# A change to a kernel

A Trainium2 kernel in raw Bass for eight cores. Each change is traced through the code before it is run; then its result is given, and at the end why.

## The inputs

From the reference program:

~~~python
D_MODEL = 1024
BATCH = 4
SEQ = 4096
DEPTH = 4
DEC_BATCH = 8
DEC_SEQ = 32
PAST_LEN = 2048
CHUNK = 64
N_MIXERS = 4
EXPAND = 2
D_INNER = EXPAND * D_MODEL
MLP_BLOCK = 128
MLP_GROUPS = 8
MLP_GROUP_W = D_INNER // MLP_GROUPS
SCONV_W = 3
CCONV_W = 31
POOL_WINDOWS = (2, 4, 8, 16)
POOL_GROUPS = len(POOL_WINDOWS)
POOL_GROUP_W = D_INNER // POOL_GROUPS
POOL_HIST = max(POOL_WINDOWS) - 1
EPS = 1e-6
kernel_name = "hybrid_streaming_encoder_step"
def setup_inputs(seed: int = 0) -> dict:
    key = jax.random.key(seed)
    ks = jax.random.split(key, 32)
    f32 = jnp.float32
    D, E = D_MODEL, D_INNER
    def nrm(k, shape, scale=1.0):
        return jax.random.normal(k, shape, f32) * scale
    return {
        "x_prompt": nrm(ks[0], (BATCH, SEQ, D)),
        "x_sample": nrm(ks[1], (DEC_BATCH, DEC_SEQ, D)),
        "state_conv_b": nrm(ks[2], (DEC_BATCH, SCONV_W - 1, E)),
        "state_conv_c": nrm(ks[3], (DEC_BATCH, CCONV_W - 1, E), 0.5),
        "state_pool_d": nrm(ks[4], (DEC_BATCH, POOL_HIST, E)),
        "c_prompt": nrm(ks[5], (BATCH, D)),
        "c_sample": nrm(ks[6], (DEC_BATCH, D)),
        "w_ada": nrm(ks[7], (DEPTH, D, 3 * D), 0.5 * D ** -0.5),
        "b_ada": nrm(ks[8], (DEPTH, 3 * D), 0.02),
        "g_norm": 1.0 + nrm(ks[9], (DEPTH, D), 0.02),
        "w_in_a": nrm(ks[10], (D, 3 * E), D ** -0.5),
        "ln_a_g": 1.0 + nrm(ks[11], (E,), 0.02),
        "ln_a_b": nrm(ks[12], (E,), 0.02),
        "w_s_a": nrm(ks[13], (MLP_GROUPS, MLP_BLOCK, MLP_BLOCK), MLP_BLOCK ** -0.5),
        "b_s_a": 1.0 + nrm(ks[14], (MLP_GROUPS, MLP_BLOCK), 0.02),
        "w_out_a": nrm(ks[15], (E, D), E ** -0.5),
        "w_in_b": nrm(ks[16], (D, 4 * E), D ** -0.5),
        "w_conv_b": nrm(ks[17], (SCONV_W, E), SCONV_W ** -0.5),
        "w_out_b": nrm(ks[18], (E, D), E ** -0.5),
        "w_in_c": nrm(ks[19], (D, 3 * E), D ** -0.5),
        "w_conv_c": nrm(ks[20], (CCONV_W, E), CCONV_W ** -0.5),
        "b_conv_c": nrm(ks[21], (E,), 0.02),
        "ln_c_g": 1.0 + nrm(ks[22], (E,), 0.02),
        "ln_c_b": nrm(ks[23], (E,), 0.02),
        "w_out_c": nrm(ks[24], (E, D), E ** -0.5),
        "w_in_d": nrm(ks[25], (D, 2 * E), D ** -0.5),
        "w_pool_d": nrm(ks[26], (POOL_GROUPS, POOL_GROUP_W, POOL_GROUP_W), POOL_GROUP_W ** -0.5),
        "scale_pool_d": 1.0 + nrm(ks[27], (E,), 0.1),
        "w_out_d": nrm(ks[28], (E, D), E ** -0.5),
        "g_final": 1.0 + nrm(ks[29], (D,), 0.02),
    }
~~~

## The kernel

This version passes the check below. Parts that the changes do not touch are left out, as marked.

~~~python
import numpy as np
import concourse.bass as bass
import concourse.mybir as mybir
from concourse.bass_utils import run_bass_kernel_spmd
F32 = mybir.dt.float32
BF16 = mybir.dt.bfloat16
ALU = mybir.AluOpType
AF = mybir.ActivationFunctionType
AX = mybir.AxisListType.X
XY = mybir.AxisListType.XY
D = 1024
E = 2048
# ... lines 13 to 16 left out
NCOL = (HALO + NPA, NPA + 32)
# ... lines 18 to 22 left out
GW = 1120
# ... lines 24 to 40 left out
def v3(v, a):
    return v.rearrange("p (a b) -> p a b", a=a)
# ... lines 43 to 46 left out
        self.sem = nc.alloc_semaphore(name)
# ... lines 48 to 50 left out
    def tick(self, *key, by=1):
        self.n += by
        self.at[key] = self.n
        return by
    def __getitem__(self, key):
        return self.known.get(key if isinstance(key, tuple) else (key,), 1)
class Pair:
    def __init__(self, known):
        self.turn = 0
        self.slot = {}
# ... lines 61 to 63 left out
    def take(self, key):
        self.turn ^= 1
        self.slot[key] = self.turn
        before = self.held.get(self.turn)
        self.held[self.turn] = key
        return self.turn, before
    def of(self, key):
        return self.known["slot"].get(key, 0)
    def emptied(self, key, signals):
        name, value = self.known["out"].get(key, ("act", 1))
        return signals[name].sem, value
class Ring:
    def __init__(self, nc, known):
        self.sem = [nc.alloc_semaphore("ring_%d" % i) for i in range(NSLOT)]
# ... lines 78 to 83 left out
    def drop(self, spec, value):
        self.log.append(("drop", spec))
        self.left[spec] = value
    def layout(self):
        order = [s for what, s in self.log if what == "ask"]
        free, place, count, after, k = list(range(NSLOT)), {}, [0] * NSLOT, {}, 0
# ... lines 90 to 104 left out
    def slot(self, spec):
        return self.plan["place"].get(spec, (0, 16))[0]
# ... lines 107 to 112 left out
def build_program(known):
    nc = bass.Bass("TRN2", target_bir_lowering=False)
    def din(name, shape):
        return nc.dram_tensor(name, list(shape), F32, kind="ExternalInput").ap()
    def dout(name, shape):
        return nc.dram_tensor(name, list(shape), F32, kind="ExternalOutput").ap()
# ... lines 119 to 121 left out
    for l, nm, nt in ((0, "a", 24), (1, "b", 32), (2, "c", 24), (3, "d", 16)):
        w_dram["in%d" % l] = din("w_in_" + nm, [nt, 128, 2048])
    for l, nm in enumerate("abcd"):
        w_dram["out%d" % l] = din("w_out_" + nm, [8, 128, 2048])
    w_dram["pool"] = din("w_pool_d", [4, 128, 2048])
    w_dram["wT"] = din("w_pv_t", [8, 128, 2048])
    w_dram["wpv"] = nc.dram_tensor("w_fold", [8, 128, 2048], BF16).ap()
# ... lines 129 to 132 left out
    wrep_d = din("wrep", [128, 1024])
    ln_a_gb = din("ln_a_gb", [2, E])
    yp = dout("yp", [8, 128, 2048])
# ... lines 136 to 141 stand in the diff
        st_out[l] = (dout(nm + "_p", [128, 16 * HIST[l]]), dout(nm + "_s", [128, 16 * HIST[l]]))
    counts = known["counts"]
    pe = Signal(nc, "pe", counts)
# ... lines 145 to 148 left out
    ps = Pair(known["psum"])
    ring = Ring(nc, known["ring"])
    dma_sem = {}
    def landing(name):
        if name not in dma_sem:
            dma_sem[name] = nc.alloc_semaphore("in_" + name)
        return dma_sem[name]
# ... lines 156 to 183 left out
    sel = sb("sel", 128)
# ... lines 185 to 190 left out
    stat = sb("stat", 36)
# ... lines 192 to 198 left out
    neghalf = stat[:, 20:21]
    def tf(lo, n):
        assert lo + n <= TMPW
        return tmp[:, lo:lo + n]
# ... lines 203 to 205 left out
    PS = nc.alloc_psum_tensor("ps", [128, 4096], F32)[:, :]
    PSB = v3(PS, 8)
# ... lines 208 to 211 left out
    def ring_ap(spec):
        i = ring.slot(spec)
        return ringT[:, i * 2048:(i + 1) * 2048]
    def whole(g, sl, late=False):
        return PSB[:, 3 * sl:3 * sl + 3, 0:span(g, late)[1] // 3]
    def pieces(g, sl, late=False):
        W = span(g, late)[1] // 3
# ... lines 219 to 250 left out
    fx = stat[:, 0:16]
# ... lines 252 to 266 left out
    MEAN, RST, TT, FM, FV = 4544, 5632, (3456, 6720, 7808), 8896, 9280
    def geo2(g):
        NI = NCOL[g]
        NC = span(g, True)[1]
        WB = NC if g == 0 else NC + 30
        return NI, NC, NI - NC, NC // 2, WB // 2, WB // 2 + 12
# ... lines 273 to 295 left out
    def tensor(h):
# ... lines 297 to 301 left out
        def slot(key):
            sl, before = ps.take(key)
            if before is not None:
                h.wait_ge(*ps.emptied(before, signals))
            return sl
        def steps(sl, W, pairs_, first=True, last=True):
# ... lines 308 to 339 left out
        def norm_bc(g, l):
            W = norm_span(g, l)[2]
# ... lines 342 to 382 left out
        def phase0(g):
# ... lines 384 to 459 left out
            def sample_stats():
                h.wait_ge(dve.sem, dve["mix", 1, 2, 3])
                h.wait_ge(act.sem, act["ssq"])
                h.matmul(PSB[:, 7, 0:2], lhsT=qsum, rhs=stat[:, SO:SO + 2], start=True, stop=True).then_inc(pe.sem, pe.tick("sst"))
# ... lines 464 to 505 left out
        def phase1(g):
            for it in range(8):
# ... lines 508 to 512 left out
                for ci in range(2):
                    c = 2 * it + ci
                    for j, nm in enumerate(("cg", "hv", "z1", "bg")):
                        if c or j > 1:
                            w = weights(specs[j]) if ci == 0 else ring_ap(specs[j])
                            inproj((nm, g, c), g, v3(w, 8), ci)
                for sp, nm in zip(specs, ("cg", "hv", "z1", "bg")):
                    ring.drop(sp, pe.at[nm, g, 2 * it + 1])
                ada_hook(1, g, it)
        def fold(q, k):
# ... lines 523 to 529 left out
            sl = slot(("fold", q, k))
# ... lines 531 to 539 left out
                                       start=(cc == 0), stop=(cc == 3))
            ins.then_inc(pe.sem, pe.tick("fold", q, k))
            if k == 3:
                for sp in wspec + ospec:
# ... lines 544 to 550 stand in the diff
                R = v3(tb(RBUF[ci], 4480), 8)
                wd = conv_taps(ci).rearrange("p (j b m) -> p j b m", j=8, b=4)
                h.wait_ge(dve.sem, dve["wd", g, c])
                h.wait_ge(landing("shift_sp%d" % ci), 96 * (8 * g + c // 2 + 1))
# ... lines 555 to 557 left out
                        for j in range(4):
                            ins = h.matmul(PSB[32 * j:32 * j + 32, 3 * sl + bk_, at:at + n], lhsT=wd[:, 4 * hf + j, b, :],
                                           rhs=R[:, 4 * hf + j, 4 * b + m0:4 * b + m0 + n], start=(b == 0 and at == 0), stop=(b == 3), skip_group_check=True)
                ins.then_inc(pe.sem, pe.tick("cv", g, c))
# ... lines 562 to 568 stand in the diff
            def ztile(c):
                spec = ("in2", 16 + c // 2, g)
                w = v3(weights(spec) if c % 2 == 0 else ring_ap(spec), 8)
# ... lines 572 to 584 stand in the diff
                    ring.ask(sp)
                if i == 0:
                    inproj_pair(2, [("ag", g, 0), ("a", g, 0)], g, [(specs[1], 0), (specs[0], 0)])
                else:
                    for nm, sp in (("ag", specs[1]), ("a", specs[0])):
                        w = weights(sp) if i % 2 == 0 else ring_ap(sp)
                        inproj((nm, g, i), g, v3(w, 8), i % 2)
                if i % 2 == 1:
                    for sp, nm in zip(specs, ("a", "ag")):
                        ring.drop(sp, pe.at[nm, g, i])
# ... lines 595 to 609 left out
            sums(13)
            fold(qa, 3)
            sums(14)
# ... lines 613 to 622 stand in the diff
                    ztile(c + 4)
                    ada_hook(2, g, c + 4)
                    if c + 4 in (7, 9, 11):
                        fold(qb, (c - 1) // 2)
        def phase3(g):
            for j, c in enumerate(CORDER3):
# ... lines 629 to 633 left out
                else:
                    for nm, sp in (("pv", specs[0]), ("z3", specs[1])):
                        w = weights(sp) if j % 2 == 0 else ring_ap(sp)
                        inproj((nm, g, c), g, v3(w, 8), c % 2, late=True)
                if j % 2 == 1:
                    for sp, nm in zip(specs, ("pv", "z3")):
                        ring.drop(sp, pe.at[nm, g, c])
# ... lines 641 to 654 left out
        def out_phase(l, g):
            W = span(g, l > 1)[1] // 3
# ... lines 657 to 677 left out
            for d in range(8):
                if d >= 2:
                    w = v3(weights(specs[d]), 16)
                    sl = slot(("o", l, g, d))
# ... lines 682 to 686 left out
        def last_out():
# ... lines 688 to 721 left out
            def bc(q):
                h.wait_ge(act.sem, act["lroot", q])
                h.wait_ge(dve.sem, dve["lapp", q - 1, 7] if q else dve["var", 0, 4])
                h.matmul(PSB[:, 6, 0:WL], lhsT=sel, rhs=bd_l, start=True, stop=True).then_inc(pe.sem, pe.tick("lbc", q))
# ... lines 726 to 755 left out
    def scalar(h):
        def warm(fn, key):
            h.activation(out=stat[:, 22:23], in_=neghalf, func=fn).then_inc(act.sem, act.tick("warm", key))
# ... lines 759 to 761 left out
        def root(g, l):
            q96 = tf(QD, norm_span(g, l)[2])[0:96, :]
            h.wait_ge(dve.sem, dve["rec", g, l])
            h.activation(out=q96, in_=q96, func=AF.Sqrt).then_inc(act.sem, act.tick("root", g, l))
        def bc_out(g, l):
            _, n, W = norm_span(g, l)
            sl = ps.of(("nbc", g, l))
            h.wait_ge(pe.sem, pe["nbc", g, l])
            h.activation(out=v3(tf(RB, n), 3), in_=PSB[:, 3 * sl:3 * sl + 3, 0:W], func=AF.Copy).then_inc(act.sem, act.tick("bc", g, l))
            ps.out[("nbc", g, l)] = ("act", act.n)
        def ada_out(l, part, scr):
            h.wait_ge(pe.sem, pe["ada", l, part])
            h.activation(out=tf(scr, 256), in_=PSB[:, 6, 0:256], func=AF.Copy).then_inc(act.sem, act.tick("ada", l, part))
# ... lines 775 to 778 left out
        def phase0(g):
            for c in range(16):
                sl = ps.of(("u", g, c))
# ... lines 782 to 788 left out
            def front(bi):
                so = (bi % 2) * 10
                b0 = first_bank if bi == 0 else 0
                for hf in range(2):
# ... lines 793 to 800 left out
                    h.activation(out=gv, in_=PS[:, b0 * 512 + hf * 1024:b0 * 512 + (hf + 1) * 1024], func=AF.Gelu,
                                 accum_out=stat[:, so + hf:so + hf + 1]).then_inc(act.sem, act.tick("vg", g, bi, hf))
# ... lines 803 to 805 left out
                    h.activation(out=tb(JK, 1024), in_=gv, func=AF.Square,
                                 accum_out=stat[:, so + 2 + hf * 6:so + 3 + hf * 6]).then_inc(act.sem, act.tick("vsq", g, bi, hf))
                    if bi == nb - 1 and hf == 0:
                        scale_w(bi - 1)
            def scale_w(bi):
# ... lines 811 to 813 left out
                h.activation(out=wr, in_=W32, func=AF.Copy, scale=stat[:, (bi % 2) * 10 + 6:(bi % 2) * 10 + 7]).then_inc(act.sem, act.tick("wr", g, bi))
            def sample_front():
                h.wait_ge(pe.sem, pe["sv"])
                h.activation(out=gvs, in_=PSB[:, 2, :], func=AF.Gelu, accum_out=stat[:, SO:SO + 1]).then_inc(act.sem, act.tick("sg"))
                h.wait_ge(act.sem, act.n)
                h.activation(out=tb(JK, 512), in_=gvs, func=AF.Square, accum_out=stat[:, SO + 1:SO + 2]).then_inc(act.sem, act.tick("ssq"))
            def sample_scale():
                h.wait_ge(landing("wss"), 64)
                h.wait_ge(pool.sem, pool["rsS"])
                h.activation(out=wrs, in_=w32s, func=AF.Copy, scale=stat[:, SO + 6:SO + 7]).then_inc(act.sem, act.tick("wrs"))
# ... lines 824 to 833 left out
            for c in range(16):
                z, nz = zt0(g, c)
                sl = ps.of(("z0", g, c))
# ... lines 837 to 847 left out
        def phase1(g):
            NC = NCOL[g]
            for c in range(16):
                CG = cut1(c)[0]
                sl = ps.of(("cg", g, c))
# ... lines 853 to 855 left out
                h.activation(out=v3(tf(CG, NC), 3), in_=whole(g, sl), func=AF.Copy).then_inc(act.sem, act.tick("cg", g, c))
                ps.out[("cg", g, c)] = ("act", act.n)
                sl = ps.of(("z1", g, c))
                h.wait_ge(pe.sem, pe["z1", g, c])
                h.activation(out=v3(ysT[:, c, 0:NC], 3), in_=whole(g, sl), func=AF.Silu).then_inc(act.sem, act.tick("z1", g, c))
                ps.out[("z1", g, c)] = ("act", act.n)
                if c % 2:
# ... lines 863 to 869 stand in the diff
                    h.wait_ge(dve.sem, dve["glu" if g else "gl", g, c - 1])
                h.wait_ge(pe.sem, pe["ag", g, c])
                h.activation(out=v3(tf(SIG, NI), 3), in_=whole(g, sl), func=AF.Sigmoid).then_inc(act.sem, act.tick("sig", g, c))
                ps.out[("ag", g, c)] = ("act", act.n)
            def square2(c):
# ... lines 875 to 878 left out
                h.activation(out=tb(SQ, NC), in_=ysT[:, c, 0:NC], func=AF.Square).then_inc(act.sem, act.tick("sq2", g, c))
            def conv_out(c):
                ci = c % 2
                sl = ps.of(("cv", g, c))
# ... lines 883 to 892 left out
            def z_out(c):
                sl = ps.of(("z2", g, c))
                if c >= 6:
                    h.wait_ge(dve.sem, dve["ys", 2, g, c - 6])
# ... lines 897 to 907 stand in the diff
                h.activation(out=ysT[:, c, 0:NC].rearrange("p (m r) -> p r m", r=2), in_=v3(t, 2), func=AF.Silu,
                             scale=prmT[:, c, 4:5], bias=prmT[:, c, 5:6]).then_inc(act.sem, act.tick("n2", g, c))
            def fold_out(q, k):
                sl = ps.of(("fold", q, k))
                h.wait_ge(pe.sem, pe["fold", q, k])
                for hf in range(2):
                    o = v3(ring_ap(("fold", 2 * q + hf)), 8)[:, 2 * k:2 * k + 2, :]
                    h.activation(out=o, in_=PSB[:, 3 * sl:3 * sl + 2, 256 * hf:256 * hf + 256], func=AF.Copy).then_inc(act.sem, act.tick("fold", q, k, hf))
# ... lines 916 to 930 left out
            z_out(1)
            conv_out(15)
            square2(14)
# ... lines 934 to 945 stand in the diff
            for c in range(2, 16):
                if c + 4 < 16:
                    z_out(c + 4)
# ... lines 949 to 952 left out
        def phase3(g):
            NC = span(g, True)[1]
            wd = H3 + (NC if g == 0 else NC + H3)
            for j, c in enumerate(CORDER3):
# ... lines 957 to 961 left out
                if g == 1:
                    h.activation(out=pv[:, 0:H3], in_=outP[3][:, c, :], func=AF.Copy).then_inc(act.sem, act.tick("hist", c))
                    h.activation(out=pv[:, H3 + NPA:2 * H3 + NPA], in_=stT[:, c, HS[3]:HS[3] + H3], func=AF.Copy).then_inc(act.sem, act.tick("hist", c, 1))
                sl = ps.of(("pv", g, c))
                h.wait_ge(pe.sem, pe["pv", g, c])
                for src, cc, n, nb, smp in pieces(g, sl, True):
                    h.activation(out=shp(pv[:, H3 + cc + smp * H3:H3 + cc + smp * H3 + n], nb), in_=src, func=AF.Copy).then_inc(act.sem, act.tick("pv", g, c))
                ps.out[("pv", g, c)] = ("act", act.n)
                sl = ps.of(("z3", g, c))
                h.wait_ge(pe.sem, pe["z3", g, c])
                h.activation(out=v3(ysT[:, c, 0:NC], 3), in_=whole(g, sl, True), func=AF.Silu).then_inc(act.sem, act.tick("ys3z", g, c))
                ps.out[("z3", g, c)] = ("act", act.n)
                if j % 2:
                    ada_hook(3, g, j // 2)
                    if g == 1 and j // 2 in (2, 4):
                        p = j // 2 // 2 - 1
                        h.wait_ge(pe.sem, pe["rows", p])
                        h.activation(out=pooled[:, 256 * p:256 * p + 256], in_=PSB[:, 6 + p, 0:256], func=AF.Copy).then_inc(act.sem, act.tick("rows", p))
# ... lines 980 to 989 left out
        def last_out():
            for d in range(8):
                square(0, 4, d)
            for u in range(28):
# ... lines 994 to 999 left out
                if u >= 10 and (u - 10) % 8 == 0:
                    q = (u - 10) // 8
                    h.wait_ge(dve.sem, dve["lspread", q])
                    h.activation(out=bd_l, in_=bd_l, func=AF.Sqrt).then_inc(act.sem, act.tick("lroot", q))
# ... lines 1004 to 1017 left out
        h.activation(out=rs_f, in_=PS[:, 0:1024], func=AF.Copy, scale=32.0).then_inc(act.sem, act.tick("rsf"))
        h.activation(out=rss_f, in_=PSB[:, 2, 0:256], func=AF.Copy, scale=32.0).then_inc(act.sem, act.tick("rssf"))
# ... lines 1020 to 1030 left out
    def vector(h):
        def rec(g, l):
            W = norm_span(g, l)[2]
# ... lines 1034 to 1038 left out
        def scale(g, l, d):
            c0, n, _ = norm_span(g, l)
            h.tensor_tensor(out=hT[:, d, c0:c0 + n], in0=xt[g][:, d, c0:c0 + n], in1=tf(RB, n), op=ALU.mult).then_inc(dve.sem, dve.tick("hs", g, l, d))
        def modulate(g, l, d):
# ... lines 1043 to 1045 left out
            for a, b, sq_ in [(c0, c0 + n, 0)] if g == 0 else [(0, NPA, 0), (NPA, NPA + 32, 1)]:
                h.tensor_scalar(out=hT[:, d, a:b], in0=hT[:, d, a:b], scalar1=gs[:, d, sq_:sq_ + 1], scalar2=mv[:, d, sq_:sq_ + 1],
                                op0=ALU.mult, op1=ALU.add).then_inc(dve.sem, dve.tick("h", g, l, d))
        def ada_add(l, part):
            mv = modv(l)
            src = PSB[:, 7, 0:256].rearrange("p (b q r) -> p q b r", b=2, q=4)
            h.wait_ge(pe.sem, pe["adat", l, part])
            for sq_ in range(2):
                h.tensor_tensor(out=mv[:, 8 * part:8 * part + 8, sq_].rearrange("p (q b) -> p q b", q=4), in0=src[:, :, :, sq_],
                                in1=badaT[:, 8 * part:8 * part + 8, l].rearrange("p (q b) -> p q b", q=4), op=ALU.add).then_inc(dve.sem, dve.tick("mod", l, part))
                if part == 1:
                    h.wait_ge(dve.sem, dve.n)
                    h.scalar_tensor_tensor(out=gsv(l)[:, :, sq_], in0=mv[:, 8:16, sq_], scalar=1.0, in1=gnT[:, :, l],
                                           op0=ALU.add, op1=ALU.mult).then_inc(dve.sem, dve.tick("gs", l))
# ... lines 1060 to 1063 left out
        def mix_bias():
# ... lines 1065 to 1067 left out
            mk = stat[:, 24:36]
# ... lines 1069 to 1076 left out
            def split(src, a, b, key):
                h.wait_ge(dve.sem, dve.n)
                h.tensor_copy(out=a, in_=src).then_inc(dve.sem, dve.tick("hi", key))
                h.wait_ge(dve.sem, dve.n)
                h.tensor_tensor(out=b, in0=src, in1=a, op=ALU.subtract).then_inc(dve.sem, dve.tick("lo", key))
            def rows(out, mh, ml, n, first, key):
                h.wait_ge(dve.sem, dve.n)
                if first:
                    h.tensor_scalar_mul(out=out, in0=hi[:, 0:n], scalar1=mc(mh)).then_inc(dve.sem, dve.tick("row", key, mh))
                else:
                    h.scalar_tensor_tensor(out=out, in0=hi[:, 0:n], scalar=mc(mh), in1=out, op0=ALU.mult, op1=ALU.add).then_inc(dve.sem, dve.tick("row", key, mh))
                h.wait_ge(dve.sem, dve.n)
                h.scalar_tensor_tensor(out=out, in0=lo[:, 0:n], scalar=mc(ml), in1=out, op0=ALU.mult, op1=ALU.add).then_inc(dve.sem, dve.tick("row", key, ml))
# ... lines 1090 to 1097 left out
            for i in range(4):
# ... lines 1099 to 1101 left out
                else:
                    h.scalar_tensor_tensor(out=oL, in0=big4[:, :, i, :], scalar=mc(8 + i), in1=oL, op0=ALU.mult, op1=ALU.add).then_inc(
# ... lines 1104 to 1121 left out
        def phase0(g):
# ... lines 1123 to 1128 left out
            def row_stats(bi):
                so = (bi % 2) * 10
                st = lambda i: stat[:, so + i:so + i + 1]
                h.wait_ge(act.sem, act["vsq", g, bi, 1])
                h.tensor_scalar(out=st(3), in0=st(0), scalar1=st(1), scalar2=1.0 / E, op0=ALU.add, op1=ALU.mult).then_inc(dve.sem, dve.tick("st3", g, bi))
                h.tensor_scalar(out=st(8), in0=st(8), scalar1=st(2), scalar2=None, op0=ALU.add).then_inc(dve.sem, dve.tick("st8", g, bi))
                h.wait_ge(dve.sem, dve["st3", g, bi])
                h.tensor_scalar(out=st(4), in0=st(3), scalar1=st(3), scalar2=-EPS, op0=ALU.mult, op1=ALU.add).then_inc(dve.sem, dve.tick("st4", g, bi))
                h.wait_ge(dve.sem, dve.n)
                h.scalar_tensor_tensor(out=st(5), in0=st(8), scalar=1.0 / E, in1=st(4), op0=ALU.mult, op1=ALU.subtract).then_inc(dve.sem, dve.tick("st5", g, bi))
                if g == 0 and bi == 0:
                    h.wait_ge(landing("ln"), 16)
                for hf in range(2):
                    h.scalar_tensor_tensor(out=vn[:, hf * 1024:(hf + 1) * 1024], in0=gvh(bi, hf), scalar=st(3), in1=gbc[:, hf * 1024:(hf + 1) * 1024],
                                           op0=ALU.subtract, op1=ALU.mult).then_inc(dve.sem, dve.tick("vn", g, bi, hf))
            def gate_u(key, oc, no):
                for bk_ in range(4):
                    y = ysT[:, 4 * bk_:4 * bk_ + 4, oc:oc + no]
                    h.wait_ge(pe.sem, pe["mix", g, key, bk_] if key != "s" else pe["mix", 1, "s", 3])
                    h.tensor_tensor(out=y, in0=v3(PSB[:, 4 + bk_, :], 4)[:, :, 0:no], in1=y, op=ALU.mult).then_inc(dve.sem, dve.tick("mix", g, key, bk_))
            def back(bi):
                gate_u(bi, blocks[bi][1], blocks[bi][2])
            def sample_stats():
                st = lambda i: stat[:, SO + i:SO + i + 1]
                h.wait_ge(pe.sem, pe["sst"])
                h.tensor_scalar(out=st(3), in0=PSB[:, 7, 0:1], scalar1=1.0 / E, scalar2=None, op0=ALU.mult).then_inc(dve.sem, dve.tick("s3"))
                h.tensor_scalar(out=st(8), in0=PSB[:, 7, 1:2], scalar1=1.0 / E, scalar2=EPS, op0=ALU.mult, op1=ALU.add).then_inc(dve.sem, dve.tick("s8"))
                h.wait_ge(dve.sem, dve["s3"])
                h.tensor_scalar(out=st(4), in0=st(3), scalar1=st(3), scalar2=None, op0=ALU.mult).then_inc(dve.sem, dve.tick("s4"))
                h.wait_ge(dve.sem, dve.n)
                h.tensor_scalar(out=st(5), in0=st(8), scalar1=st(4), scalar2=None, op0=ALU.subtract).then_inc(dve.sem, dve.tick("s5"))
                for q in range(4):
                    r = slice(32 * q, 32 * q + 32)
                    h.scalar_tensor_tensor(out=vns[r, :], in0=gvs[r, :], scalar=stat[r, SO + 3:SO + 4], in1=gbc[r, 512 * q:512 * q + 512],
                                           op0=ALU.subtract, op1=ALU.mult).then_inc(dve.sem, dve.tick("vns", q))
            def vrows_work():
                h.wait_ge(pool.sem, pool["rsS"])
                h.tensor_scalar(out=gvs, in0=gvs, scalar1=stat[:, SO + 3:SO + 4], scalar2=stat[:, SO + 6:SO + 7],
                                op0=ALU.subtract, op1=ALU.mult).then_inc(dve.sem, dve.tick("vr0"))
                for q in range(4):
                    r = slice(32 * q, 32 * q + 32)
                    h.wait_ge(dve.sem, dve.n)
                    h.tensor_tensor(out=gvs[r, :], in0=gvs[r, :], in1=gbc[r, 512 * q:512 * q + 512], op=ALU.mult).then_inc(dve.sem, dve.tick("vr1", q))
# ... lines 1172 to 1186 left out
            for c in range(16):
# ... lines 1188 to 1191 left out
                h.tensor_tensor(out=ysT[:, c, 0:NCOL[g]], in0=ysT[:, c, 0:NCOL[g]], in1=z, op=ALU.mult).then_inc(dve.sem, dve.tick("ys", 0, g, c))
# ... lines 1193 to 1199 left out
        def phase1(g):
            NC = NCOL[g]
            H = 2
            wd = NC if g == 0 else NC + H
            for c in range(16):
# ... lines 1205 to 1211 left out
                sl = ps.of(("hv", g, c))
                h.wait_ge(act.sem, act["cg", g, c])
                h.wait_ge(pe.sem, pe["hv", g, c])
                for src, cc, n, nb, smp in pieces(g, sl):
                    h.tensor_tensor(out=shp(p[:, H + cc + smp * H:H + cc + smp * H + n], nb), in0=shp(tf(CG + cc, n), nb), in1=src,
                                    op=ALU.mult).then_inc(dve.sem, dve.tick("hv", g, c))
                ps.out[("hv", g, c)] = ("dve", dve.n)
                if g == 0:
# ... lines 1220 to 1224 left out
                    h.tensor_copy(out=outP[1][:, c, :], in_=p[:, NC:NC + H]).then_inc(dve.sem, dve.tick("pt", g, c))
                else:
                    h.wait_ge(dve.sem, dve.n)
                    h.tensor_copy(out=outP[1][:, c, :], in_=p[:, NPA:NPA + H]).then_inc(dve.sem, dve.tick("cb_p", c))
                    h.tensor_copy(out=outS[1][:, c, :], in_=p[:, NC + H:NC + 2 * H]).then_inc(dve.sem, dve.tick("cb_s", c))
                h.tensor_scalar_mul(out=a[:, 0:wd], in0=p[:, 2:2 + wd], scalar1=prmT[:, c, 2:3]).then_inc(dve.sem, dve.tick("t2", g, c))
                for k in (1, 0):
                    h.wait_ge(dve.sem, dve.n)
                    h.scalar_tensor_tensor(out=a[:, 0:wd], in0=p[:, k:k + wd], scalar=prmT[:, c, k:k + 1], in1=a[:, 0:wd],
                                           op0=ALU.mult, op1=ALU.add).then_inc(dve.sem, dve.tick("tap", g, c, k))
                sl = ps.of(("bg", g, c))
                h.wait_ge(pe.sem, pe["bg", g, c])
                h.wait_ge(dve.sem, dve.n)
                for src, cc, n, nb, smp in pieces(g, sl):
                    h.tensor_tensor(out=shp(tf(CG + cc, n), nb), in0=shp(a[:, cc + smp * H:cc + smp * H + n], nb), in1=src,
                                    op=ALU.mult).then_inc(dve.sem, dve.tick("bg", g, c))
                ps.out[("bg", g, c)] = ("dve", dve.n)
                h.wait_ge(act.sem, act["z1", g, c])
                h.wait_ge(dve.sem, dve.n)
                h.tensor_tensor(out=ysT[:, c, 0:NC], in0=ysT[:, c, 0:NC], in1=tf(CG, NC), op=ALU.mult).then_inc(dve.sem, dve.tick("ys", 1, g, c))
                if c % 2:
# ... lines 1246 to 1252 stand in the diff
            if g == 0:
                h.tensor_copy(out=hist3, in_=stT[:, :, HS[3]:HS[3] + 15]).then_inc(dve.sem, dve.tick("hist3"))
            def glu(c):
                ci = c % 2
                G = tb(GB[ci], GW)
# ... lines 1258 to 1266 left out
                sl = ps.of(("a", g, c))
                h.wait_ge(act.sem, act["sig", g, c])
                h.wait_ge(pe.sem, pe["a", g, c])
                for src, cc, n, nb, smp in pieces(g, sl):
                    h.tensor_tensor(out=even_odd(G, H + cc + smp * H, n, nb), in0=pairs(tf(SIG + cc, n), nb), in1=pairs(src, nb),
                                    op=ALU.mult).then_inc(dve.sem, dve.tick("gl", g, c))
# ... lines 1273 to 1278 left out
                else:
                    t = NPA - 2 * (NI // 3)
                    h.tensor_tensor(out=outP[2][:, c, :], in0=tf(SIG + NPA - H, H), in1=PSB[:, 3 * sl + 2, t - H:t], op=ALU.mult).then_inc(dve.sem, dve.tick("cc_p", c))
                    h.tensor_tensor(out=outS[2][:, c, :], in0=tf(SIG + NI - H, H), in1=PSB[:, 3 * sl + 2, NI // 3 - H:NI // 3], op=ALU.mult).then_inc(
                        dve.sem, dve.tick("glu", g, c))
                    ps.out[("a", g, c)] = ("dve", dve.n)
            def taps(c):
                ci = c % 2
                wd = conv_taps(ci).rearrange("p (a m r) -> p a m r", a=32, r=2)
                mk = bass.AP(dmask.tensor, dmask.offset, [list(dmask.ap[0]), [0, 32], [1, 16], [0, 2]])
                wt = wrepT[:, c, :]
                wt = bass.AP(wt.tensor, wt.offset, [list(wt.ap[0]), [2, 32], [0, 16], [1, 2]])
# ... lines 1291 to 1294 left out
                h.tensor_tensor(out=wd, in0=mk, in1=wt, op=ALU.mult).then_inc(dve.sem, dve.tick("wd", g, c))
            def fold_out(q, k, eng):
                sl = ps.of(("fold", q, k))
# ... lines 1298 to 1302 left out
                    for hf in range(2):
                        o = v3(ring_ap(("fold", 2 * q + hf)), 8)[:, 2 * k:2 * k + 2, :]
                        h.tensor_copy(out=o, in_=PSB[:, 3 * sl:3 * sl + 2, 256 * hf:256 * hf + 256]).then_inc(dve.sem, dve.tick("fold", q, k, hf))
                if k == 0:
# ... lines 1307 to 1334 stand in the diff
                y = ysT[:, c, 0:NC]
                h.wait_ge(act.sem, act["n2", g, c])
                h.tensor_tensor(out=y, in0=y, in1=tb(ZS[c % 6], NC), op=ALU.mult).then_inc(dve.sem, dve.tick("ys", 2, g, c))
            for i in range(16):
# ... lines 1339 to 1361 left out
        def phase3(g):
            NC = span(g, True)[1]
            HL = HALO - LATE
            wd = H3 + (NC if g == 0 else NC + H3)
# ... lines 1366 to 1372 left out
            for j, c in enumerate(CORDER3):
# ... lines 1374 to 1378 left out
                if g == 0:
                    h.tensor_scalar_mul(out=pv[:, HL:HL + H3], in0=pv[:, HL:HL + H3], scalar1=maskc[:, 0:1]).then_inc(dve.sem, dve.tick("pvm", c))
                    h.wait_ge(dve.sem, dve.n)
                    h.tensor_copy(out=outP[3][:, c, :], in_=pv[:, NC:NC + H3]).then_inc(dve.sem, dve.tick("pvt", c))
# ... lines 1383 to 1385 left out
                else:
                    h.tensor_tensor_scan(out=cur, data0=pv, data1=pad[:, PD - win:PD - win + wd], initial=0.0, op0=ALU.add, op1=ALU.subtract).then_inc(
                        dve.sem, dve.tick("sum", g, j))
                dl = tf(DL[j % 2], NC)
                h.wait_ge(dve.sem, dve.n)
                for a, n, sh in ([(0, NC, 0)] if g == 0 else [(0, NPA, 0), (NPA, 32, H3)]):
                    h.scalar_tensor_tensor(out=dl[:, a:a + n], in0=cur[:, H3 + a + sh:H3 + a + sh + n], scalar=1.0 / win,
                                           in1=pv[:, H3 + a + sh:H3 + a + sh + n], op0=ALU.mult, op1=ALU.subtract).then_inc(dve.sem, dve.tick("dl", g, j))
                if g == 0:
                    h.tensor_tensor(out=fx, in0=cur[:, H3 + HL:H3 + HL + 16], in1=invc[:, gq * 16:(gq + 1) * 16], op=ALU.mult).then_inc(dve.sem, dve.tick("fx", j))
                    h.wait_ge(dve.sem, dve.n)
                    h.tensor_tensor(out=dl[:, HL:HL + 16], in0=fx, in1=pv[:, H3 + HL:H3 + HL + 16], op=ALU.subtract).then_inc(dve.sem, dve.tick("dl", g, j))
# ... lines 1398 to 1401 left out
                h.scalar_tensor_tensor(out=ysT[:, c, 0:NC], in0=dl, scalar=prmT[:, c, 6:7], in1=ysT[:, c, 0:NC], op0=ALU.mult, op1=ALU.mult).then_inc(
                    dve.sem, dve.tick("ys", 3, g, c))
        def out_phase(l, g):
            gate = modv(l)
            xo, nc_ = span(g, l > 1)
            W = nc_ // 3
            gn, ln, lag = norm_of(l, g)
            plan = apply_plan(lag)
            if g == 1:
                h.tensor_tensor(out=gdiff, in0=gate[:, 16:24, 1], in1=gate[:, 16:24, 0], op=ALU.subtract).then_inc(dve.sem, dve.tick("gdiff", l))
            for d in range(8):
                x = xt[g]
                sl = ps.of(("o", l, g, d))
                xv = v3(x[:, d, xo:xo + nc_], 3)
                h.wait_ge(pe.sem, pe["o", l, g, d])
                h.scalar_tensor_tensor(out=xv, in0=PSB[:, 3 * sl:3 * sl + 3, 0:W], scalar=gate[:, 16 + d, 0:1], in1=xv,
                                       op0=ALU.mult, op1=ALU.add).then_inc(dve.sem, dve.tick("x", l, g, d))
                if g == 1:
                    xs = x[:, d, NPA:NPA + 32]
                    h.wait_ge(dve.sem, dve.n)
                    h.scalar_tensor_tensor(out=xs, in0=PSB[:, 3 * sl + 2, W - 32:W], scalar=gdiff[:, d:d + 1], in1=xs,
                                           op0=ALU.mult, op1=ALU.add).then_inc(dve.sem, dve.tick("x", l, g, d))
# ... lines 1424 to 1431 left out
        def last_out():
# ... lines 1433 to 1435 left out
            def residual(u):
# ... lines 1437 to 1439 left out
                for a, b, sq_ in ([(0, WL, 0)] if q < 2 else [(0, WL - 32, 0), (WL - 32, WL, 1)]):
                    xs = x[:, d, q * WL + a:q * WL + b]
                    h.scalar_tensor_tensor(out=xs, in0=PSB[:, bank, a:b], scalar=gate[:, 16 + d, sq_:sq_ + 1], in1=xs,
                                           op0=ALU.mult, op1=ALU.add).then_inc(dve.sem, dve.tick("res", u))
                ps.out[("l", u - u % 3)] = ("dve", dve.n)
            def rstd(q):
# ... lines 1446 to 1452 left out
                h.tensor_tensor(out=v3(bd_l, 4), in0=bass.AP(sd_l.tensor, sd_l.offset, [list(sd_l.ap[0]), [0, 4], [1, QL]]),
                                in1=bass.AP(mk_l.tensor, mk_l.offset, [list(mk_l.ap[0]), [1, 4], [0, QL]]), op=ALU.mult).then_inc(dve.sem, dve.tick("lspread", q))
            def apply(q, d):
                xs = x[:, d, q * WL:(q + 1) * WL]
                h.wait_ge(pe.sem, pe["lbc", q])
                h.scalar_tensor_tensor(out=xs, in0=xs, scalar=gfT[:, d:d + 1], in1=PSB[:, 6, 0:WL], op0=ALU.mult, op1=ALU.mult).then_inc(
                    dve.sem, dve.tick("lapp", q, d))
            def apply_a(d):
# ... lines 1461 to 1464 left out
                h.scalar_tensor_tensor(out=xs, in0=xs, scalar=gfT[:, d:d + 1], in1=tf(RB, n), op0=ALU.mult, op1=ALU.mult).then_inc(dve.sem, dve.tick("ya", d))
            for u in range(28):
                if u < 24:
# ... lines 1468 to 1471 left out
                    if u >= 10 and (u - 10) % 8 == 0:
                        rstd((u - 10) // 8)
# ... lines 1474 to 1484 left out
        h.memset(sel, 1.0 / 32).then_inc(dve.sem, dve.tick("sel"))
# ... lines 1486 to 1512 left out
    def gpsimd(h):
        def refill(spec, sig=None, value=None):
# ... lines 1515 to 1528 left out
        def phase0(g):
# ... lines 1530 to 1533 left out
            def rsqrt(bi):
                so = (bi % 2) * 10
                h.wait_ge(dve.sem, dve["st5", g, bi])
                h.tensor_tensor(out=stat[:, so + 6:so + 7], in0=stat[:, so + 5:so + 6], in1=neghalf, op=ALU.pow).then_inc(pool.sem, pool.tick("rs", g, bi))
            for bi in range(nb):
                if g == 1 and bi == 4:
                    h.wait_ge(dve.sem, dve["s5"])
                    h.tensor_tensor(out=stat[:, SO + 6:SO + 7], in0=stat[:, SO + 5:SO + 6], in1=neghalf, op=ALU.pow).then_inc(pool.sem, pool.tick("rsS"))
# ... lines 1542 to 1560 left out
        def fold_end(q):
# ... lines 1562 to 1564 left out
            for hf in range(2):
                for nxt in ring.after(ospec[hf]):
                    h.wait_ge(landing("folded%d" % hf), 16 * (4 - q))
                    i = ring.slot(nxt)
# ... lines 1569 to 1571 left out
        def phase2(g):
            NI, NC, CO, HC, WC, RW = geo2(g)
# ... lines 1574 to 1576 left out
            for i in range(16):
# ... lines 1578 to 1583 left out
                G = tb(GB[ci], GW)
# ... lines 1585 to 1587 left out
                for n in range(6, 16):
                    r, j = divmod(n, 8)
                    src = G[16 * j:16 * j + 16, r * GW // 2 + CO // 2:r * GW // 2 + CO // 2 + RW]
                    h.dma_start(out=R[64 * r:64 * r + 64, j, 0:RW], in_=bass.AP(src.tensor, src.offset, [list(src.ap[0]), [1, 4], [1, RW]])).then_inc(
# ... lines 1592 to 1627 left out
    def sync(h):
        def phase0(g):
            if g == 0:
# ... lines 1631 to 1634 left out
                h.wait_ge(dve.sem, dve["row", "sb", 4])
# ... lines 1636 to 1650 left out
        def spread_norm(gn, ln):
# ... lines 1652 to 1656 left out
            row = nrow_d[k, :, 0:W]
            h.dma_start(out=v3(tf(RB, n), 3), in_=bass.AP(row.tensor, row.offset, [[0, 128], [384, 3], [1, W]])).then_inc(landing("norm"), 16)
# ... lines 1659 to 1663 left out
        def phase2(g):
            NI, NC, CO, HC, WC, RW = geo2(g)
            def spread(i):
                ci = i % 2
                R = v3(tb(RBUF[ci], 4480), 8)
                G = tb(GB[ci], GW)
# ... lines 1670 to 1672 left out
                for j in range(6):
                    src = G[16 * j:16 * j + 16, CO // 2:CO // 2 + RW]
                    h.dma_start(out=R[0:64, j, 0:RW], in_=bass.AP(src.tensor, src.offset, [list(src.ap[0]), [1, 4], [1, RW]])).then_inc(
                        landing("shift_sp%d" % ci), 16)
            def gather(c):
                ci = c % 2
                Y = v3(tb(YB[ci], 2 * HC), 2)
# ... lines 1680 to 1685 stand in the diff
                    gather(i - 2)
            gather(14)
            qa, qb = FOLDS[g]
            gather(15)
# ... lines 1690 to 1695 stand in the diff
        def last_out():
            for u in range(24):
                if u >= 12 and (u - 12) % 8 < 4:
# ... lines 1699 to 1743 left out
    notes["psum"] = {"slot": ps.slot, "out": ps.out}
    notes["ring"] = ring.layout()
    return nc, notes
def kernel(**inp):
# ... lines 1748 to 1756 left out
    for nm in "bcd":
        shared["w_in_" + nm] = w_tiles(f("w_in_" + nm), 256)
    for nm in "abcd":
        shared["w_out_" + nm] = w_tiles(f("w_out_" + nm), 128)
# ... lines 1761 to 1802 left out
    blank = {"counts": {}, "psum": {"slot": {}, "out": {}}, "ring": {"place": {}, "after": {}, "left": {}}, "first_bank": {}, "bank": {}}
# ... lines 1804 to 1821 left out
~~~

## The check

Each version is built for the chip and then run in the instruction-level simulator with its race detector on. The run must end, and the outputs must be finite and agree with the reference within bounds. A version can fail by a data race, a semaphore race, a deadlock, NaN or inf, wrong values, a read of memory that it has not written, or a refusal by the build. The simulator fills memory that was never written with NaN and refuses most reads of bytes that still belong to an earlier tile.

## Change 1, to the kernel above

~~~diff
--- before.py
+++ after.py
@@ -136,6 +136,7 @@
     ysm = dout("ysm", [8, 128, 32])
     vrows = dout("vrows", [32, E])
     nrow_d = nc.dram_tensor("norm_rows", [8, 3, 384], F32).ap()
+    stat_d = nc.dram_tensor("stat_rows", [4, 4, 264], F32).ap()
     st_out = {}
     pd_o = dout("pd", [128, 512])
     for l, nm in ((1, "cb"), (2, "cc")):
@@ -544,7 +545,7 @@
                     ring.drop(sp, pe.n)
         def phase2(g):
             NI, NC, CO, HC, WC, RW = geo2(g)
-            W = NC // 3
+            W = NC // 4
             def conv(c):
                 ci = c % 2
                 sl = slot(("cv", g, c))
@@ -562,7 +563,7 @@
             def sums(c):
                 h.wait_ge(act.sem, act["sq2", g, c])
                 for src, b in ((ysT[:, c, 0:NC], 6), (tb(SQ, NC), 7)):
-                    for q in range(3):
+                    for q in range(4):
                         ins = h.matmul(PSB[32 * q:32 * q + 32, b, 0:W], lhsT=onesE, rhs=src[:, q * W:(q + 1) * W],
                                        start=(c == 0), stop=(c == 15), skip_group_check=True)
                 ins.then_inc(pe.sem, pe.tick("sum2", g, c))
@@ -572,13 +573,6 @@
                 inproj(("z2", g, c), g, w, c % 2, late=True)
                 if c % 2:
                     ring.drop(spec, pe.n)
-            def bcast(nm, src_o, sig, val):
-                sl = slot((nm, g))
-                h.wait_ge(sig.sem, val)
-                for q in range(3):
-                    ins = h.matmul(PSB[:, 3 * sl + q, 0:W], lhsT=sel[32 * q:32 * q + 32, :], rhs=tf(src_o, W)[32 * q:32 * q + 32, :],
-                                   start=True, stop=True)
-                ins.then_inc(pe.sem, pe.tick(nm, g))
             for i in range(16):
                 specs = [("in2", i // 2, g), ("in2", 8 + i // 2, g)]
                 for sp in specs:
@@ -613,10 +607,8 @@
             ztile(2)
             sums(15)
             ztile(3)
-            bcast("mean", FM, dve, dve["mean", g])
             ztile(4)
             fold(qb, 0)
-            bcast("rstd", FV, act, act["root2", g])
             ztile(5)
             for c in range(2, 16):
                 if c + 4 < 16:
@@ -863,7 +855,7 @@
                     ada_hook(1, g, c // 2)
         def phase2(g):
             NI, NC, CO, HC, WC, RW = geo2(g)
-            W = NC // 3
+            W = NC // 4
             def sigmoid(c):
                 sl = ps.of(("ag", g, c))
                 if c:
@@ -897,11 +889,6 @@
                 h.wait_ge(pe.sem, pe["z2", g, c])
                 h.activation(out=v3(tb(ZS[c % 6], NC), 3), in_=whole(g, sl, True), func=AF.Silu).then_inc(act.sem, act.tick("z2", g, c))
                 ps.out[("z2", g, c)] = ("act", act.n)
-            def bc2(nm, dst):
-                sl = ps.of((nm, g))
-                h.wait_ge(pe.sem, pe[nm, g])
-                h.activation(out=v3(tf(dst, NC), 3), in_=PSB[:, 3 * sl:3 * sl + 3, 0:W], func=AF.Copy).then_inc(act.sem, act.tick(nm, g))
-                ps.out[(nm, g)] = ("act", act.n)
             def norm_silu(c):
                 t = tf(TT[c % 3], NC)
                 h.wait_ge(dve.sem, dve["n2", g, c])
@@ -934,12 +921,10 @@
             square2(15)
             z_out(2)
             z_out(3)
-            bc2("mean", MEAN)
             h.wait_ge(dve.sem, dve["var", g])
-            h.activation(out=tf(FV, W)[0:96, :], in_=tf(FV, W)[0:96, :], func=AF.Sqrt).then_inc(act.sem, act.tick("root2", g))
+            h.activation(out=tf(FV, W), in_=tf(FV, W), func=AF.Sqrt).then_inc(act.sem, act.tick("root2", g))
             warm(AF.Silu, ("z2", g))
             z_out(4)
-            bc2("rstd", RST)
             norm_silu(0)
             z_out(5)
             norm_silu(1)
@@ -1246,7 +1231,7 @@
                     ada_hook(1, g, c // 2)
         def phase2(g):
             NI, NC, CO, HC, WC, RW = geo2(g)
-            W = NC // 3
+            W = NC // 4
             H = 30
             for q in range(2):
                 h.memset(tb(GB[q], GW), 0.0).then_inc(dve.sem, dve.tick("g0", g, q))
@@ -1307,28 +1292,28 @@
                     h.tensor_copy(out=stT[:, 4 * q:4 * q + 4, HS[3]:HS[3] + 15], in_=v3(PSB[:, 3 * sl + 2, 0:64], 4)[:, :, 0:15]).then_inc(dve.sem, dve.tick("sh3", q))
                 if eng == "dve":
                     ps.out[("fold", q, k)] = ("dve", dve.n)
-            m, v = tf(FM, W)[0:96, :], tf(FV, W)[0:96, :]
+            m, v = tf(FM, W), tf(FV, W)
             def variance():
                 h.wait_ge(pe.sem, pe["sum2", g, 15])
-                h.tensor_copy(out=m, in_=PSB[0:96, 6, 0:W]).then_inc(dve.sem, dve.tick("mean", g))
+                h.tensor_copy(out=m, in_=PSB[:, 6, 0:W]).then_inc(dve.sem, dve.tick("mean", g))
                 h.wait_ge(dve.sem, dve.n)
                 h.tensor_tensor(out=v, in0=m, in1=m, op=ALU.mult).then_inc(dve.sem, dve.tick("m2", g))
                 h.wait_ge(dve.sem, dve.n)
-                h.scalar_tensor_tensor(out=v, in0=PSB[0:96, 7, 0:W], scalar=1.0, in1=v, op0=ALU.mult, op1=ALU.subtract).then_inc(dve.sem, dve.tick("v1", g))
+                h.scalar_tensor_tensor(out=v, in0=PSB[:, 7, 0:W], scalar=1.0, in1=v, op0=ALU.mult, op1=ALU.subtract).then_inc(dve.sem, dve.tick("v1", g))
                 h.wait_ge(dve.sem, dve.n)
                 h.tensor_scalar(out=v, in0=v, scalar1=0.0, scalar2=EPS, op0=ALU.max, op1=ALU.add).then_inc(dve.sem, dve.tick("v2", g))
                 h.wait_ge(dve.sem, dve.n)
                 h.reciprocal(out=v, in_=v).then_inc(dve.sem, dve.tick("var", g))
             def center(c):
                 if c == 0:
-                    h.wait_ge(act.sem, act["mean", g])
+                    h.wait_ge(landing("mean"), 16 * g + 16)
                 if c >= 3:
                     h.wait_ge(act.sem, act["n2", g, c - 3])
                 h.tensor_tensor(out=tf(TT[c % 3], NC), in0=ysT[:, c, 0:NC], in1=tf(MEAN, NC), op=ALU.subtract).then_inc(dve.sem, dve.tick("ctr", g, c))
             def normalise(c):
                 t = tf(TT[c % 3], NC)
                 if c == 0:
-                    h.wait_ge(act.sem, act["rstd", g])
+                    h.wait_ge(landing("rstd"), 16 * g + 16)
                 h.wait_ge(dve.sem, dve["ctr", g, c])
                 h.tensor_tensor(out=t, in0=t, in1=tf(RST, NC), op=ALU.mult).then_inc(dve.sem, dve.tick("n2", g, c))
             def product(c):
@@ -1680,6 +1665,12 @@
                 h.wait_ge(act.sem, act["cv", g, c])
                 for hf in range(2):
                     h.dma_start(out=v3(ysT[64 * hf:64 * hf + 64, c, 0:NC], 2), in_=Y[:, hf, :]).then_inc(landing("back%d" % ci), 16)
+            def spread_stat(nm, k, src, dst, sig, value):
+                h.wait_ge(sig.sem, value)
+                row = stat_d[k, :, 0:NC // 4]
+                h.dma_start(out=row, in_=tf(src, NC // 4)[0:128:32, :]).then_inc(landing("stat_row"), 16)
+                h.wait_ge(landing("stat_row"), 16 * k + 16)
+                h.dma_start(out=v3(tf(dst, NC), 4), in_=bass.AP(row.tensor, row.offset, [[0, 128], [264, 4], [1, NC // 4]])).then_inc(landing(nm), 16)
             for i in range(16):
                 spread(i)
                 if i >= 2:
@@ -1690,6 +1681,8 @@
             for hf in range(2):
                 h.wait_ge(dve.sem, dve["fold", qa, 3, hf])
                 h.dma_start(out=w_dram["wpv"][2 * qa + hf], in_=ring_ap(("fold", 2 * qa + hf))).then_inc(landing("folded%d" % hf), 16)
+            spread_stat("mean", 2 * g, FM, MEAN, dve, dve["mean", g])
+            spread_stat("rstd", 2 * g + 1, FV, RST, act, act["root2", g])
             for hf in range(2):
                 h.wait_ge(act.sem, act["fold", qb, 3, hf])
                 h.dma_start(out=w_dram["wpv"][2 * qb + hf], in_=ring_ap(("fold", 2 * qb + hf))).then_inc(landing("folded%d" % hf), 16)
~~~

### Trace

1. Hunks in order.
- Line 139: DRAM `stat_d` [4, 4, 264] F32.
- PE `phase2`: `W = NC // 4`. `sums` runs q = 0..3 over banks 6 and 7, so partitions 96-127 are now written. `bcast` and both calls go, and with them two PSUM slots, the waits on `dve["mean", g]` and `act["root2", g]`, and the ticks `mean` and `rstd`.
- ACT: `W = NC // 4`. `bc2` and its two calls go; `root2` covers 128 partitions of FV.
- DVE: `m`, `v` and the PSUM reads cover 128 partitions. `center(0)` and `normalise(0)` wait on the landings `mean` and `rstd`.
- SP: `spread_stat` stores four rows to DRAM and reads them back to all partitions of MEAN or RST. It is called twice after the `qa` fold store.

2. Sizes. `stat_d` has 264 columns, so NC is at most 1056. FM = 8896 and FV = 9280 are 384 apart; W shrinks from a third of NC to a quarter, so both still fit. MEAN to RST is 1088, so NC = 1056 fits. The constants behind `span` for g = 0 are left out. There NC must be a multiple of 3 (`whole`) and of 2 (`HC`); divisibility by 4 rests on unprinted values. A non-multiple would fail in `v3(tf(dst, NC), 4)`, but nothing printed shows one.

3. Is the fourth matmul in `sums` legal? Output `PSB[96:128, b, 0:W]` holds at most 264 fp32, inside one bank. `conv` already writes `PSB[32 * j:32 * j + 32, ...]` up to j = 3 with 32-wide weights. The Trainium skill's PSUM page says `first_mm` clears one bank over the quadrants written, so the four chains, each in its own quadrant, do not clear each other. At c = 0 all four start; c = 7 adds; c = 15 ends. PE matmuls complete in program order, so the `sum2` tick after q = 3 of bank 7 covers all eight.

4. Statistics. `onesE` gives every partition of a quadrant the same sum, so row 32q holds columns qW to (q+1)W. `variance` waits on `pe["sum2", g, 15]`, copies columns 0:W of bank 6 on all 128 partitions, and `scalar_tensor_tensor` has one PSUM input. FM and FV are written on all 128 partitions before `root2` reads FV behind `dve["var", g]`. No unwritten byte is read there.

5. Data path of `spread_stat`. The source `tf(src, W)[0:128:32, :]` is four rows, matching `stat_d[k, :, 0:W]`. The read-back `[[0, 128], [264, 4], [1, W]]` has row step 264, equal to the tensor's, and the destination is [128, 4, W]. Block q lands at columns qW, the cut that `sums` used. The destination's leading dim is the partition, and later dims stay in the row. Both sides are F32, so plain SP DMA needs no cast.

6. Semaphores. `stat_row` takes 16 per call: k = 0, 1, 2, 3 gives 16, 32, 48, 64, and the waits are `16 * k + 16`. Each call waits before the next increment is issued, so one DMA's partial counts cannot fill another's wait. `mean` and `rstd` reach 16 for g = 0 and 32 for g = 1, matching `16 * g + 16`. The skill's DMA page requires the first DMA's completion wait before a dependent DMA; the `stat_row` wait is exactly that.

7. The removed PE waits: did they protect banks 6 and 7 from the next writer while `variance` reads them? PE now runs ztile 2, 3, 4, fold(qb, 0), ztile 5, then ztile 6 and `ada_hook(2, g, 6)`. Slots alternate x, y, x, y, x, so `ztile(5)` takes the slot of `ztile(4)` and waits for ACT's `z2` 4. On ACT `z_out(4)` follows `h.wait_ge(dve.sem, dve["var", g])` and `root2`. Thus PE passes `ztile(5)` only after the last DVE read of both banks. The order survives through ACT.

8. Slot cycles. Formerly `ztile(5)` waited for fold(qb, 0) to be emptied; now `ztile(6)` does. A drain that allowed the earlier wait allows the later one. Two takes fewer per g keeps the parity, and from ztile 7 on the predecessors are the same: fold 1 takes the slot of 6, and 9 takes that of fold 1.

9. Could SP block on `dve["fold", qa, 3, hf]` while DVE sits at `center(0)`? In the old order, `ztile(3)` takes the slot of fold(qa, 3), ACT reaches `bc2("mean")` after `z_out(3)`, and `center(0)` waits on that. So in a kernel that ends, DVE drains fold(qa, 3) before `center(0)`. The same placement feeds SP now. `dve["mean", g]` needs sums(15), which needs sq2 15 and the data returned by `gather(15)`, issued earlier on SP. `root2` needs only `var` and z_out 3. The later `act["fold", qb, 3, hf]` wait holds back nothing that the spreads need.

10. Overwrite hazards on MEAN, RST and TT. The conv buffers may share these columns. `dve["mean", g]` lies behind sums(15), hence behind conv(15) on PE and the squaring of the gathered ysT. DVE's own glu work comes earlier on its queue, as conv needed it. ZS and TT already lived beside MEAN and RST. For g = 1, DVE's g = 0 reads of MEAN and RST precede its `mean` tick, on which SP waits. The exact layout is left out, but the ordering does not depend on it.

11. Reuse of FM and FV while a DMA reads them. The store finishes before SP issues the read-back, and DVE waits on that read-back's landing at `center(0)` or `normalise(0)`. So g = 1's `tensor_copy` into FM comes later. ACT's in-place Sqrt on FV completes before SP reads it, through `act["root2", g]`. Each DRAM row index k is used once.

12. Leftover `W`. It is printed in `sums`, `root2`, `m` and `v`. A use inside the omitted lines of `conv` or `conv_out` cannot be ruled out; geometry there is available as HC and WC.

13. Weighing. The riskiest new accesses are the DMA read-backs into MEAN and RST and the later PE writes to banks 6 and 7. The first are closed by the landing waits and the `stat_row` wait, the second by the `z2` 4 slot wait behind `var`. Remaining doubt is NC's divisibility for g = 0 and hidden uses of `W`. The version should pass.

Verdict before the run: it passes the check (chance of passing: 86 in 100).

### Result

The version passed the check. It also gave the right result on a Trainium2 chip.

## Why change 1 passed

A near version failed with a semaphore race:

~~~text
SemaphoreRace: SP (I-22898) increments semaphore 145:in_stat from 16 to 32 and is not ordered after DVE (I-20482)'s wait for it >= 16, which can be met by SP (I-22894) (incremented it to 16) and also by this update: on hardware the wait may pass after either.
~~~

From that version to this one:

~~~diff
--- before.py
+++ after.py
@@ -1307,5 +1307,5 @@
             def center(c):
                 if c == 0:
-                    h.wait_ge(landing("stat"), 32 * g + 16)
+                    h.wait_ge(landing("mean"), 16 * g + 16)
                 if c >= 3:
                     h.wait_ge(act.sem, act["n2", g, c - 3])
@@ -1314,5 +1314,5 @@
                 t = tf(TT[c % 3], NC)
                 if c == 0:
-                    h.wait_ge(landing("stat"), 32 * g + 32)
+                    h.wait_ge(landing("rstd"), 16 * g + 16)
                 h.wait_ge(dve.sem, dve["ctr", g, c])
                 h.tensor_tensor(out=t, in0=t, in1=tf(RST, NC), op=ALU.mult).then_inc(dve.sem, dve.tick("n2", g, c))
@@ -1666,10 +1666,10 @@
                 for hf in range(2):
                     h.dma_start(out=v3(ysT[64 * hf:64 * hf + 64, c, 0:NC], 2), in_=Y[:, hf, :]).then_inc(landing("back%d" % ci), 16)
-            def spread_stat(k, src, dst, sig, value):
+            def spread_stat(nm, k, src, dst, sig, value):
                 h.wait_ge(sig.sem, value)
                 row = stat_d[k, :, 0:NC // 4]
                 h.dma_start(out=row, in_=tf(src, NC // 4)[0:128:32, :]).then_inc(landing("stat_row"), 16)
                 h.wait_ge(landing("stat_row"), 16 * k + 16)
-                h.dma_start(out=v3(tf(dst, NC), 4), in_=bass.AP(row.tensor, row.offset, [[0, 128], [264, 4], [1, NC // 4]])).then_inc(landing("stat"), 16)
+                h.dma_start(out=v3(tf(dst, NC), 4), in_=bass.AP(row.tensor, row.offset, [[0, 128], [264, 4], [1, NC // 4]])).then_inc(landing(nm), 16)
             for i in range(16):
                 spread(i)
@@ -1682,6 +1682,6 @@
                 h.wait_ge(dve.sem, dve["fold", qa, 3, hf])
                 h.dma_start(out=w_dram["wpv"][2 * qa + hf], in_=ring_ap(("fold", 2 * qa + hf))).then_inc(landing("folded%d" % hf), 16)
-            spread_stat(2 * g, FM, MEAN, dve, dve["mean", g])
-            spread_stat(2 * g + 1, FV, RST, act, act["root2", g])
+            spread_stat("mean", 2 * g, FM, MEAN, dve, dve["mean", g])
+            spread_stat("rstd", 2 * g + 1, FV, RST, act, act["root2", g])
             for hf in range(2):
                 h.wait_ge(act.sem, act["fold", qb, 3, hf])
~~~

The easiest place to break was how DVE learns that MEAN and RST have landed. In the near version both read-backs ended in `.then_inc(landing("stat"), 16)`, and `center(0)` waited for `32 * g + 16`. For g = 0 that is >= 16. Before issuing the second read-back SP waits only for `act["root2", g]` and its own `stat_row` count; neither implies that `center(0)` has passed its wait or that the first read-back has landed. So SP's next increment, 16 to 32, is ordered neither after that wait nor after the increments it counts, and the message reports the race on `in_stat`. The two SP instructions named are likely the mean and rstd read-backs of g = 0.

The skill's DMA page gives the harm: each of 16 engines posts its own +1, so engines of the second read-back can fill a count of 16 before MEAN has fully landed. It asks for one semaphore per in-flight slot.

`landing(nm)` gives each read-back its own semaphore, with waits of 16 and 32 over g. The g = 1 increment of `mean` comes after `dve["mean", g]` of g = 1, and that tick follows `center(0)` of g = 0 on DVE's queue; `rstd` is ordered likewise through `root2` and `var`. `stat_row` may be shared because SP itself waits for each count before issuing the next store.

The trace in hindsight. The forecast was right. Step 6 decided it, but incompletely: it matches the counts of `mean` and `rstd`, and argues non-overlap only for `stat_row`, "Each call waits before the next increment is issued". For `mean` and `rstd` the order between g = 0's wait and g = 1's increment appears only in part, in step 10, for the reads of MEAN and RST. The danger of one shared semaphore for both read-backs is never named, and the weighing cites just "the landing waits and the `stat_row` wait".

Steps 2 and 12 left NC's divisibility and hidden uses of `W` open on left-out lines, and step 10 left the buffer layout open; the pass and the correct chip result settle these for this version's shapes.

To carry over. When a change hands data to another engine through several DMAs, check for each semaphore on which a wait names less than the total of the DMAs in flight that the next DMA's increment is issued only after the wait on the previous count has passed or after the increments which that wait counts have landed; if the waiter is another engine and neither order holds, matching counts do not suffice, and here each read-back was given its own semaphore.
